# A change to a kernel

A Trainium2 kernel in raw Bass. Each change is traced through the code before it is run; then its result is given, and at the end why.

## The inputs

From the reference program:

~~~python
D_MODEL = 1024
BATCH = 1
SEQ = 512
DEPTH = 1
CHUNK = 64
HEAD_DIM = 64
A_HEADS = 8
A_LEFT_CHUNKS = 8
A_BAND = (A_LEFT_CHUNKS + 1) * CHUNK
A_MAX_REL = 128
B_Q_HEADS = 8
B_KV_HEADS = 2
B_GROUP = B_Q_HEADS // B_KV_HEADS
B_WINDOW = 128
B_BAND_CHUNKS = B_WINDOW // CHUNK
B_BAND = B_BAND_CHUNKS * CHUNK
D_A = A_HEADS * HEAD_DIM
D_BQ = B_Q_HEADS * HEAD_DIM
D_BKV = B_KV_HEADS * HEAD_DIM
N_BRANCH = 2
D_IN = 3 * D_A + D_BQ + 2 * D_BKV + N_BRANCH * D_MODEL
D_FF = ((8 * D_MODEL // 3 + 255) // 256) * 256
ROPE_THETA = 10000.0
RMS_EPS = 1e-6
FFN_RES = 0.5
NEG_INF = -1e30
kernel_name = "hybrid_chunked_relbias_swa_sink_macaron"
_drawn_inputs = setup_inputs
def setup_inputs(seed: int = 0) -> dict:
    key = jax.random.key(seed)
    ks = jax.random.split(key, 16)
    f32 = jnp.float32
    def w(k, shape, fan_in):
        return jax.random.normal(k, shape, f32) * (fan_in ** -0.5)
    def gain(k):
        return 1.0 + 0.02 * jax.random.normal(k, (DEPTH, D_MODEL), f32)
    return {
        "x": jax.random.normal(ks[0], (BATCH, SEQ, D_MODEL), f32),
        "g_ffn1": gain(ks[1]),
        "w_ffn1_gu": w(ks[2], (DEPTH, D_MODEL, 2 * D_FF), D_MODEL),
        "w_ffn1_down": w(ks[3], (DEPTH, D_FF, D_MODEL), D_FF),
        "g_mix": gain(ks[4]),
        "w_in": w(ks[5], (DEPTH, D_MODEL, D_IN), D_MODEL),
        "a_rel_bias": 0.5 * jax.random.normal(ks[6], (DEPTH, A_HEADS, 2 * A_MAX_REL + 1), f32),
        "b_sinks": jax.random.normal(ks[7], (DEPTH, B_Q_HEADS), f32),
        "w_branch_a": w(ks[8], (DEPTH, D_A, D_MODEL), D_A),
        "w_branch_b": w(ks[9], (DEPTH, D_BQ, D_MODEL), D_BQ),
        "w_out": w(ks[10], (DEPTH, D_MODEL, D_MODEL), D_MODEL),
        "g_ffn2": gain(ks[11]),
        "w_ffn2_gu": w(ks[12], (DEPTH, D_MODEL, 2 * D_FF), D_MODEL),
        "w_ffn2_down": w(ks[13], (DEPTH, D_FF, D_MODEL), D_FF),
        "g_final": 1.0 + 0.02 * jax.random.normal(ks[14], (D_MODEL,), f32),
    }
def setup_inputs(seed=0):
    import zlib
    import numpy as np
    out = dict(_drawn_inputs(seed))
    spreads = {}
    factors = {'g_ffn1': 6.101, 'g_mix': 8.0, 'b_sinks': 8.0, 'g_ffn2': 7.181, 'g_final': 2.873}
    for name, (base, spread) in spreads.items():
        noise = np.random.default_rng([zlib.crc32(name.encode()), seed]).standard_normal(out[name].shape)
        drawn = base * np.exp(spread * noise) if base else spread * noise
        out[name] = __import__('jax').numpy.asarray(drawn.astype(out[name].dtype))
    for name, factor in factors.items():
        out[name] = (out[name] * factor).astype(out[name].dtype)
    return out
~~~

## The kernel

This version passes the check below. Parts that the changes do not touch are left out, as marked.

~~~python
from contextlib import ExitStack
import concourse.bass as bass
from concourse import mybir
ALU = mybir.AluOpType
ACT = mybir.ActivationFunctionType
F32 = mybir.dt.float32
F32R = mybir.dt.float32r
P = 128
D = 1024
S = 512
FF = 2816
DK = D // P
FK = FF // P
QT = S // P
CH = 64
HD = 64
HEADS = 8
D_ATT = HEADS * HD
MAX_REL = 128
EPS = 1e-6
SCALE = HD ** -0.5
MASKED = -1e30 / SCALE
CW = 256
GU = FF // CW
DOWN_KB = (6, 5, 6, 5)
# ... lines 26 to 32 stand in the diff
GA0 = KVB0 + 4 * HD
GB0 = GA0 + D
FFN_CHUNKS = 2 * GU + NPAIR * len(DOWN_KB)
C_MIX = FFN_CHUNKS
MIX = [("qa", 0, DK), ("ka", 0, DK), ("va", 0, DK), ("va", 1, DK),
       ("qa", 1, DK), ("ka", 1, DK), ("kvb", 0, DK), ("qb", 0, DK), ("qb", 1, DK)]
for _c in range(NPAIR):
    MIX += [("ga", _c, DK), ("ya", _c, DK // 2)]
for _c in range(NPAIR):
    MIX += [("gb", _c, DK), ("yb", _c, DK // 2)]
N_TILED = len(MIX)
MIX += [("out", _c, DK) for _c in range(NPAIR)]
C_OUT = C_MIX + N_TILED
C_FFN2 = C_MIX + len(MIX)
# ... lines 47 to 54 stand in the diff
NH = 2 * HEADS
def kb_of(c):
    if C_MIX <= c < C_FFN2:
        return MIX[c - C_MIX][2]
    d = c if c < C_MIX else c - C_FFN2
    return DK if d < 2 * GU else DOWN_KB[(d - 2 * GU) % len(DOWN_KB)]
def tile_kind(tau):
    c, m = TILES[tau]
    kind, i, _ = MIX[c]
    if kind == "kvb":
        kind = ("kb", "vb")[m]
    return kind, i, m
def is_partial(tau):
    return tile_kind(tau)[:2] == ("va", 0)
ROPED = [t for t in range(len(TILES)) if tile_kind(t)[0] in ("qb", "kb")]
GATES = [t for t in range(len(TILES)) if tile_kind(t)[0] in ("ga", "gb")]
SCALED = [t for t in range(len(TILES)) if tile_kind(t)[0] in ("qa", "ka", "ga", "gb")]
# ... lines 72 to 84 stand in the diff
            own = [tau % 2]
        banks.append(own)
        start.append([] if (kind, i) == ("va", 1) else [(b, count[b]) for b in own])
        if not is_partial(tau):
            for b in own:
                count[b] += 1
        done.append([(b, count[b]) for b in own])
    return banks, start, done
BANKS, MAY_START, READ = plan_banks()
def scratch_reader(tau):
    def slots(t):
        kind = tile_kind(t)[0]
        return {"qa": {tile_kind(t)[2]}, "ka": {tile_kind(t)[2]}, "ga": {tile_kind(t)[2]}, "gb": {tile_kind(t)[2]},
                "qb": {0, 1}, "kb": {0, 1}}.get(kind, set())
    for t in range(tau - 1, -1, -1):
        if slots(t) & slots(tau):
            if t in GATES:
                return t + 2
            return t
    return None
def ropes(s):
    return [TILES.index(x) for x in FILL[s] if TILES.index(x) in ROPED]
def score_at(s, i):
    return sum(n_keys(s, j)[1] for j in range(i))
def loaded_at(c):
    qb = C_MIX + MIX.index(("qb", 0, DK))
# ... lines 111 to 116 left out
def build(nc, x, g_ffn1, w_ffn1_gu, w_ffn1_down, g_mix, w_in, a_rel_bias, b_sinks, w_branch_a,
# ... lines 118 to 122 left out
    def psum(name, shape):
        return ctx.enter_context(nc.psum_tensor(name, shape, F32))
    def sem(name):
        return ctx.enter_context(nc.semaphore(name))
    with ctx:
        raw = sb(ctx, "raw", [P, 2, DK, CW])
        w_hl = sb(ctx, "w_hl", [P, 2, 2, DK, CW], F32R)
# ... lines 130 to 176 left out
        pj = psum("pj", [P, 4, S])
        ps = psum("ps", [P, 2, S])
        po = psum("po", [P, 2, S])
        raw_in = [sem("raw_in0"), sem("raw_in1")]
        first_in = sem("first_in")
# ... lines 182 to 189 left out
        x_in = [sem(f"x_in{i}") for i in range(NPAIR)]
# ... lines 191 to 201 left out
        h_set = sem("h_set")
# ... lines 203 to 205 left out
        acc_done = sem("acc_done")
        ms_done = sem("ms_done")
        rms_sqrt = sem("rms_sqrt")
        r_done = sem("r_done")
        gate_scaled = sem("gate_scaled")
        silu_done = sem("silu_done")
        gated = sem("gated")
        hid_hi = sem("hid_hi")
        hid_lo = sem("hid_lo")
        h_done = sem("h_done")
        ext_set = sem("ext_set")
        ext_out = sem("ext_out")
# ... lines 218 to 224 stand in the diff
        rope_sum = sem("rope_sum")
        split_hi = sem("split_hi")
        rot_hi = sem("rot_hi")
        gate_tanh = sem("gate_tanh")
        merged_sum = sem("merged_sum")
        merged_lo = sem("merged_lo")
        s_done = sem("s_done")
        s_used = sem("s_used")
        neg_done = sem("neg_done")
        exp_own = sem("exp_own")
        exp_done = sem("exp_done")
        p_done = sem("p_done")
        t_done = sem("t_done")
        pt_hi = sem("pt_hi")
        pt_lo = sem("pt_lo")
        pv_done = sem("pv_done")
        o_hi = sem("o_hi")
        o_lo = sem("o_lo")
        last_down = sem("last_down")
        yt_done = sem("yt_done")
        yt_sq = sem("yt_sq")
        yt_used = sem("yt_used")
        y_done = sem("y_done")
        y_act = sem("y_act")
        out_done = sem("out_done")
        def f32(ap):
# ... lines 251 to 256 stand in the diff
        def wait_used(eng, c):
            if C_MIX <= c < C_OUT:
                eng.wait_ge(tile_done, 2 * (c - C_MIX + 1))
            else:
                eng.wait_ge(used, used_at(c))
        def wait_read(eng, tau):
            for b, n in READ[tau]:
                eng.wait_ge(tile_read[b], n)
        block = ctx.enter_context(nc.Block())
        @block.sync
        def _(sp):
            def load(c, slot, halves):
                if not isinstance(c, int) or c >= 2:
                    sp.wait_ge(lo_done, c - 1)
                for dst, src in halves:
                    sp.dma_start(dst, src).then_inc(raw_in[slot], 16)
            def by_rows(slot, src, kb):
                k = kb // 2
                return [(raw[:, slot, 0:k, :], src[:, 0:k, :]), (raw[:, slot, k:kb, :], src[:, k:kb, :])]
            def load_ffn(c0, w_gu, w_down):
                gu = w_gu[0].rearrange("(k p) n -> p k n", p=P)
                down = w_down[0].rearrange("(k p) n -> p k n", p=P)
                first = 1 if c0 == 0 else 0
                with sp.Fori(first, GU) as p:
                    for j in range(2):
                        slot = (c0 + j) % 2
                        load(p * 2 + (c0 + j), slot,
                             by_rows(slot, gu[:, :, bass.ds(p * CW + j * FF, CW)], DK))
                d0 = c0 + 2 * GU
                with sp.Fori(0, NPAIR) as n:
                    for j, (k0, kb) in enumerate(zip(DOWN_K0, DOWN_KB)):
# ... lines 288 to 305 stand in the diff
            win = w_in[0].rearrange("(k p) n -> p k n", p=P)
            wa = w_branch_a[0].rearrange("(k p) n -> p k n", p=P)
            wb = w_branch_b[0].rearrange("(g t p) n -> g p t n", g=2, t=4)
            wo = w_out[0].rearrange("(k p) n -> p k n", p=P)
            col0 = {"qa": QA0, "ka": KA0, "kvb": KVB0, "ga": GA0, "gb": GB0}
            for n, (kind, i, kb) in enumerate(MIX):
                c = C_MIX + n
                slot = c % 2
                cols = slice(i * CW, (i + 1) * CW)
                if kind == "qb":
                    halves = []
                    for j in range(2):
                        for g in range(2):
                            c1 = QB0 + (2 * i + j + 4 * g) * HD
                            halves.append((raw[:, slot, :, (2 * j + g) * HD:(2 * j + g + 1) * HD],
                                           win[:, :, c1:c1 + HD]))
                elif kind == "va":
                    rows_of = win[:, 4 * i:4 * i + 4, VA0:VA0 + 2 * CW]
                    wide = raw[:, slot, :, :].rearrange("p (k two) n -> p k (two n)", two=2)
                    halves = [(wide[:, 0:2, :], rows_of[:, 0:2, :]), (wide[:, 2:4, :], rows_of[:, 2:4, :])]
                elif kind == "ya":
                    halves = by_rows(slot, wa[:, :, cols], kb)
                elif kind == "yb":
                    halves = [(raw[g * HD:(g + 1) * HD, slot, 0:kb, :], wb[g][:, :, cols]) for g in range(2)]
                elif kind == "out":
                    halves = by_rows(slot, wo[:, :, cols], kb)
                else:
                    c1 = col0[kind] + i * CW
                    halves = by_rows(slot, win[:, :, c1:c1 + CW], kb)
                load(c, slot, halves)
            load_ffn(C_FFN2, w_ffn2_gu, w_ffn2_down)
            for i in range(QT):
                sp.wait_ge(y_act if i % 2 else y_done, i // 2 + 1)
                sp.dma_start(out[0, i * P:(i + 1) * P, :], y[:, i, :]).then_inc(out_done, 16)
            sp.wait_ge(out_done, 16 * QT)
        @block.gpsimd
        def _(pl):
# ... lines 343 to 363 left out
            def rotate(n):
                pl.wait_ge(rope_swap, n + 1)
# ... lines 366 to 369 left out
                pl.wait_ge(rope_cos, n + 1)
# ... lines 371 to 384 left out
            pl.wait_ge(acc_done, 3 * NPAIR)
            pl.dma_start(g_fin[:, :], g_final.partition_broadcast(P)).then_inc(fin_in, 16)
        @block.scalar
        def _(act):
            def split(c, slot, kb):
                act.wait_ge(raw_in[slot], loaded_at(c))
                if c >= 2:
                    wait_used(act, c - 2)
                nc.scalar.activation(w_hl[:, slot, 0, 0:kb, :], raw[:, slot, 0:kb, :],
                                     ACT.Copy).then_inc(hi_done, 1)
            def split_at(c_of, reg, slot, kb):
                per, base = c_of
                act.wait_ge(raw_in[slot], reg * (16 * per) + loaded_at(base))
                act.wait_ge(used, reg * per + used_at(base - 2))
                nc.scalar.activation(w_hl[:, slot, 0, 0:kb, :], raw[:, slot, 0:kb, :],
# ... lines 400 to 406 left out
            def squares(n, pair):
                if n or pair:
                    act.wait_ge(acc_done, NPAIR * n + pair)
                nc.scalar.activation(silu[:, :, :], h[:, 2 * pair:2 * pair + 2, :], ACT.Square).then_inc(sq_pair, 1)
            def preload(func):
                nc.scalar.activation(spare[:, :], eps[:, :], func)
            def root(n):
                preload(ACT.Sqrt)
                act.wait_ge(ms_done, n + 1)
                nc.scalar.activation(r_row[:, :], po[:, 0, :], ACT.Sqrt, bias=eps[:, :],
                                     scale=1.0 / D).then_inc(rms_sqrt, 1)
                if n == 1:
                    nc.scalar.activation(r_col[:, :], po[:, 1, 0:QT], ACT.Sqrt, bias=eps[:, :],
                                         scale=1.0 / D).then_inc(rms_sqrt, 1)
            act.wait_ge(first_in, 16)
            copy_hi(w_hl[:, 0, 0, 0:FIRST_KB, :], raw[:, 0, 0:FIRST_KB, :]).then_inc(first_hi, 1)
            act.wait_ge(gain_set, 1)
            for f in range(DK):
# ... lines 425 to 437 stand in the diff
                    act.wait_ge(gate_scaled, p + (f * GU + 1))
                    nc.scalar.activation(silu[:, :, :], silu[:, :, :], ACT.Silu).then_inc(silu_done, 1)
                def hidden(p):
                    act.wait_ge(gated, p + (f * GU + 1))
                    nc.scalar.activation(hid[:, 0, bass.ds(p * 2, 2), :], work[:, :, :],
                                         ACT.Copy).then_inc(hid_hi, 1)
                split(c0 + 2, c0 % 2, DK)
                root(2 * f)
                gate(0)
                split(c0 + 3, (c0 + 1) % 2, DK)
                hidden(0)
                gate(1)
# ... lines 450 to 455 left out
                split(d0, d0 % 2, DOWN_KB[0])
                hidden(GU - 1)
                for n in range(NPAIR):
                    for j in range(1, 5):
                        c = d0 + 4 * n + j
                        if c < N_CHUNKS:
                            split(c, c % 2, kb_of(c))
                    if f == 0:
                        prepare(1, 2 * n)
                        prepare(1, 2 * n + 1)
                        squares(1, n)
                    elif n:
# ... lines 468 to 471 left out
                for j, i in enumerate((2, 3, 0, 1)):
                    if n or j:
                        act.wait_ge(yt_sq, QT * n + j)
                    if j == 2:
                        act.wait_ge(yt_used, 2 * n + 1)
                    nc.scalar.activation(junk[:, 0:w], turned(n, i), ACT.Square,
                                         accum_out=sumsq[:, i, n:n + 1]).then_inc(yt_sq, 1)
            ffn_act(0, 0)
            def start_chunk(c):
                c += C_MIX + 1
                split(c, c % 2, kb_of(c))
            def evacuate(tau):
# ... lines 484 to 490 stand in the diff
                    copy_hi((qa if kind == "qa" else kk)[:, t, 0, :], scr[:, m, :]).then_inc(split_hi, 1)
                elif kind == "va":
                    act.wait_ge(tile_done, tau + 1)
                    act.wait_ge(r_done, 3)
                    for j in BANKS[tau]:
                        last = nc.scalar.activation(vv[:, :, 0, j, 0:3:2, :],
                                                    pj[:, j, :].rearrange("p (a b d) -> p a b d", a=4, b=2),
                                                    ACT.Copy, scale=r_col[:, j:j + 1])
                    last.then_inc(split_hi, 1)
                elif kind == "vb":
                    act.wait_ge(tile_done, tau + 1)
                    for j in range(QT):
                        last = nc.scalar.activation(vv[:, 0, 0, j, 0:3:2, :],
                                                    bank[:, j * P:(j + 1) * P].rearrange("p (b d) -> p b d", b=2),
# ... lines 505 to 512 stand in the diff
                    last.then_inc(rope_swap, 1)
                elif kind in ("ga", "gb"):
                    act.wait_ge(scaled, SCALED.index(tau) + 1)
                    nc.scalar.activation(scr[:, m, :], scr[:, m, :], ACT.Tanh, scale=0.5).then_inc(gate_tanh, 1)
                elif kind == "yb":
                    n = MERGED.index(tau)
                    act.wait_ge(merged_sum, n + 1)
                    copy_hi(qa[:, t // 2, t % 2, :], sc[:, n % 2, 0:S]).then_inc(split_hi, 1)
            def rotated_hi(tau):
                kind, i, m = tile_kind(tau)
                act.wait_ge(rope_sum, ROPED.index(tau) + 1)
                copy_hi(qb[:, 2 * i + m, 0, :] if kind == "qb" else kk[:, 0, 0, :], scr[:, 0, :]).then_inc(rot_hi, 1)
            def exponentials(s, i, at):
# ... lines 526 to 528 left out
                own = nc.scalar.activation(e, e, ACT.Exp, bias=neg[:, s % 2, i:i + 1],
                                           accum_out=rows[:, s % 2, i:i + 1])
                if s >= HEADS:
                    hq = (s - HEADS) // 2 + 4 * (s % 2)
                    own.then_inc(exp_own, 1)
                    own = nc.scalar.activation(esink[:, s % 2, i:i + 1], sinks[:, hq:hq + 1], ACT.Exp,
                                               bias=neg[:, s % 2, i:i + 1])
                own.then_inc(exp_done, 1)
            def turned_hi(s, i):
# ... lines 538 to 543 left out
                copy_hi(pt[:, 0, j0:j0 + nj, i * P:(i + 1) * P],
                        pj[:, 2 + u % 2, 0:n].rearrange("p (j q) -> p j q", q=P)).then_inc(pt_hi, 1)
# ... lines 546 to 549 left out
            for c, m in BEFORE:
                if m == 0:
                    start_chunk(c)
                if tau == 0:
                    root(1)
                if tau == 2:
                    evacuate(0)
                    evacuate(1)
                if tau >= 2:
                    evacuate(tau)
                tau += 1
            for i in range(QT):
                exponentials(0, i, score_at(0, i))
# ... lines 563 to 575 stand in the diff
                        for x in ropes(s - 1):
                            rotated_hi(x)
                for c, m in FILL[s]:
                    if m == 0:
                        start_chunk(c)
                    evacuate(tau)
                    tau += 1
            output_hi(NH // 2 - 1)
            start_chunk(AFTER[0][0])
            for c, m in AFTER:
                if m == 1:
                    start_chunk(c + 1)
                evacuate(tau)
                tau += 1
            for n in range(NPAIR):
                c = C_OUT + n + 2
                prepare(2, 2 * n)
                prepare(2, 2 * n + 1)
# ... lines 594 to 602 stand in the diff
            act.wait_ge(r_done, 5)
            for i in range(1, QT, 2):
                nc.scalar.activation(y[:, i, :], yg[:, i, :], ACT.Copy, scale=r_col[:, i:i + 1]).then_inc(y_act, 1)
        @block.vector
        def _(ve):
            own = [0]
            def link(ins):
                own[0] += 1
                ins.then_inc(dve, 1)
                ve.wait_ge(dve, own[0])
            def minus_hi(dst, src, hi):
                return nc.vector.tensor_tensor(dst, src, f32(hi), ALU.subtract)
            def split(c, slot, kb):
                ve.wait_ge(hi_done, c + 1)
                minus_hi(w_hl[:, slot, 1, 0:kb, :], raw[:, slot, 0:kb, :],
                         w_hl[:, slot, 0, 0:kb, :]).then_inc(lo_done, 1)
# ... lines 619 to 622 left out
            def sums(n, pair):
                ve.wait_ge(sq_pair, NPAIR * n + pair + 1)
                if pair == 0:
                    nc.vector.tensor_tensor(scr[:, 0, :], silu[:, 0, :], silu[:, 1, :], ALU.add).then_inc(acc_done, 1)
                else:
                    link(nc.vector.tensor_tensor(scr[:, 0, :], scr[:, 0, :], silu[:, 0, :], ALU.add))
                    nc.vector.tensor_tensor(scr[:, 0, :], scr[:, 0, :], silu[:, 1, :], ALU.add).then_inc(acc_done, 1)
                ve.wait_ge(acc_done, NPAIR * n + pair + 1)
            def inverse(n):
                ve.wait_ge(rms_sqrt, n + 1 + (n == 2))
                nc.vector.reciprocal(r_row[:, :], r_row[:, :]).then_inc(r_done, 1)
                if n == 1:
                    ve.wait_ge(rms_sqrt, 3)
                    nc.vector.reciprocal(r_col[:, :], r_col[:, :]).then_inc(r_done, 1)
                ve.wait_ge(r_done, (1, 3, 4)[n])
            ve.wait_ge(gain_t, 1)
            nc.vector.tensor_copy(gains[:, :, :].rearrange("p n k -> p (n k)"), pj[:, 3, 0:3 * DK]).then_inc(gain_set, 1)
            ve.wait_ge(gain_set, 1)
            ve.wait_ge(first_hi, 1)
            minus_hi(w_hl[:, 0, 1, 0:FIRST_KB, :], raw[:, 0, 0:FIRST_KB, :],
                     w_hl[:, 0, 0, 0:FIRST_KB, :]).then_inc(first_lo, 1)
# ... lines 644 to 655 stand in the diff
                near = P + MAX_REL - 1
                nc.vector.tensor_scalar(extrow[:, 0:near], relrow[:, 1:near + 1], 1.0 / SCALE, None,
                                        ALU.mult).then_inc(ext_set, 1)
                link(nc.vector.memset(extrow[:, near:EXT], 1.0 / SCALE))
                nc.vector.tensor_scalar(extrow[:, near:EXT], extrow[:, near:EXT],
                                        relrow[:, 2 * MAX_REL:2 * MAX_REL + 1], None, ALU.mult).then_inc(ext_set, 1)
                ve.wait_ge(ext_out, 16)
            def ffn_dve(c0, f):
                def scale_gate(p, banks=pj):
                    if not isinstance(p, int) or p:
                        ve.wait_ge(gated, p + f * GU)
                    ve.wait_ge(used, p * 2 + used_at(c0))
                    for m in range(2):
                        last = nc.vector.tensor_tensor(silu[:, m, :], banks[:, m, :], r_row[:, :], ALU.mult)
                    last.then_inc(gate_scaled, 1)
                def product(p):
                    ve.wait_ge(silu_done, p + (f * GU + 1))
                    ve.wait_ge(used, p * 2 + used_at(c0 + 1))
                    nc.vector.tensor_tensor(work[:, :, :], silu[:, :, :], pj[:, 2:4, :],
# ... lines 675 to 679 left out
                split(c0 + 2, c0 % 2, DK)
# ... lines 681 to 684 left out
                split(c0 + 3, (c0 + 1) % 2, DK)
                product(0)
                hidden_lo(0)
                scale_gate(1, ps)
                with ve.Fori(1, GU - 1) as p:
                    split(p * 2 + (c0 + 2), c0 % 2, DK)
                    product(p)
                    hidden_lo(p)
                    split(p * 2 + (c0 + 3), (c0 + 1) % 2, DK)
                    scale_gate(p + 1)
                d0 = c0 + 2 * GU
                split(d0, d0 % 2, DOWN_KB[0])
# ... lines 697 to 699 left out
                def add(n):
# ... lines 701 to 703 left out
                    for m in range(2):
# ... lines 705 to 709 left out
                        link(nc.vector.scalar_tensor_tensor(work[:, m, :], pj[:, 2 * (n % 2) + m, :], 0.5,
# ... lines 711 to 713 left out
                for n in range(NPAIR):
                    for j in range(1, 5):
                        c = d0 + 4 * n + j
                        if c < N_CHUNKS:
                            split(c, c % 2, kb_of(c))
# ... lines 719 to 721 left out
                    if f == 0:
                        prepare(1, 2 * n, h[:, 2 * n, :])
                        prepare(1, 2 * n + 1, h[:, 2 * n + 1, :])
                        sums(1, n)
# ... lines 726 to 728 left out
                ve.wait_ge(fin_in, 16)
                for i in range(QT):
                    if i == 2:
                        ve.wait_ge(yt_sq, QT * n + 2)
                    last = nc.vector.tensor_tensor(yg[:, i, at:at + w], turned(n, i), g_fin[:, at:at + w], ALU.mult)
                    if i % 2:
                        last.then_inc(yt_used, 1)
            ffn_dve(0, 0)
            def start_chunk(c):
                c += C_MIX + 1
                split(c, c % 2, kb_of(c))
            def evacuate(tau):
# ... lines 741 to 747 stand in the diff
                    if (before := scratch_reader(tau)) is not None:
                        wait_read(ve, before)
                    ve.wait_ge(tile_done, tau + 1)
                    nc.vector.tensor_tensor(scr[:, m, :], bank, r_row[:, :], ALU.mult).then_inc(scaled, 1)
                if kind in ("qa", "ka"):
                    dst = qa if kind == "qa" else kk
                    ve.wait_ge(split_hi, SPLIT.index(tau) + 1)
                    minus_hi(dst[:, t, 1, :], scr[:, m, :], dst[:, t, 0, :]).then_inc(read, 1)
                elif kind in ("ga", "gb"):
                    ve.wait_ge(gate_tanh, GATES.index(tau) + 1)
                    ve.sem_inc(read, 1)
                elif kind == "va":
                    ve.wait_ge(split_hi, SPLIT.index(tau) + 1)
                    for j in BANKS[tau]:
                        src = pj[:, j, :].rearrange("p (a b d) -> p a b d", a=4, b=2)
                        for b in range(2):
                            last = nc.vector.scalar_tensor_tensor(
                                vv[:, :, 1, j, 2 * b, :], src[:, :, b, :], r_col[:, j:j + 1],
                                f32(vv[:, :, 0, j, 2 * b, :]), ALU.mult, ALU.subtract)
                        last.then_inc(tile_read[j], 1)
                elif kind == "vb":
                    ve.wait_ge(split_hi, SPLIT.index(tau) + 1)
                    for j in range(QT):
                        last = nc.vector.scalar_tensor_tensor(
                            vv[:, 0, 1, j, 0:3:2, :], bank[:, j * P:(j + 1) * P].rearrange("p (b d) -> p b d", b=2),
                            r_col[:, j:j + 1], f32(vv[:, 0, 0, j, 0:3:2, :]), ALU.mult, ALU.subtract)
                    last.then_inc(read, 1)
# ... lines 775 to 781 stand in the diff
                    nc.vector.scalar_tensor_tensor(y_gated[:, t, :], scr[:, m, :], 1.0, bank, ALU.add,
                                                   ALU.mult).then_inc(read, 1)
                elif kind == "yb":
                    n = MERGED.index(tau)
                    if n >= 2:
                        ve.wait_ge(merged_lo, n - 1)
                    ve.wait_ge(tile_done, tau + 1)
                    merged = sc[:, n % 2, 0:S]
                    nc.vector.scalar_tensor_tensor(merged, scr[:, m, :], 1.0, bank, ALU.add,
                                                   ALU.mult).then_inc(read, 1)
                    wait_read(ve, tau)
                    nc.vector.tensor_tensor(merged, merged, y_gated[:, t, :], ALU.add).then_inc(merged_sum, 1)
                    ve.wait_ge(split_hi, SPLIT.index(tau) + 1)
                    minus_hi(pt[:, t // 4, t % 4, :], merged, qa[:, t // 2, t % 2, :]).then_inc(merged_lo, 1)
            def rotated_lo(tau):
                kind, i, m = tile_kind(tau)
                dst = qb[:, 2 * i + m, :, :] if kind == "qb" else kk[:, 0, :, :]
                ve.wait_ge(rot_hi, ROPED.index(tau) + 1)
                minus_hi(dst[:, 1, :], scr[:, 0, :], dst[:, 0, :]).then_inc(tile_read[BANKS[tau][0]], 1)
            def scored(s, i):
# ... lines 802 to 815 left out
                nc.vector.tensor_tensor_reduce(sc[:, s % 2, at:at + n], ps[:, u % 2, 0:n], table, SCALE, MASKED,
# ... lines 817 to 835 left out
            def turned_lo(s, i):
# ... lines 837 to 841 left out
                minus_hi(pt[:, 1, :, :][cut], pj[:, 2 + u % 2, 0:n].rearrange("p (j q) -> p j q", q=P),
# ... lines 843 to 848 left out
            for c, m in BEFORE:
                if m == 0:
                    start_chunk(c)
                if tau == 0:
                    inverse(1)
                if tau == 2:
                    evacuate(0)
                    evacuate(1)
                if tau >= 2:
                    evacuate(tau)
                tau += 1
            for i in range(QT):
                scored(0, i)
            probabilities(0)
# ... lines 863 to 875 stand in the diff
                        for x in ropes(s - 1):
                            rotated_lo(x)
                if s + 1 < NH:
                    probabilities(s + 1)
                for c, m in FILL[s]:
                    if m == 0:
                        start_chunk(c)
                    evacuate(tau)
                    tau += 1
            output_lo(NH // 2 - 1)
            start_chunk(AFTER[0][0])
            for c, m in AFTER:
                if m == 1:
                    start_chunk(c + 1)
                evacuate(tau)
                tau += 1
            for n in range(NPAIR):
                c = C_OUT + n + 2
                wait_used(ve, C_OUT + n)
                for m in range(2):
                    k = 2 * n + m
                    nc.vector.scalar_tensor_tensor(h[:, k, :], pj[:, 2 * (n % 2) + m, :], 0.5, h[:, k, :], ALU.mult,
# ... lines 898 to 901 left out
                sums(2, n)
                split(c, c % 2, kb_of(c))
# ... lines 904 to 913 left out
        def _(pe):
# ... lines 915 to 927 left out
            nc.tensor.transpose(pj[:, 3, 0:3 * DK], grow[:, :], ident[0:3 * DK, 0:3 * DK]).then_inc(gain_t, 1)
            def turn_x(f):
                if f % 2 == 0:
                    pe.wait_ge(x_in[f // 2], 16)
                if f >= 4:
                    pe.wait_ge(h_set, f - 3)
# ... lines 934 to 939 left out
            def ffn_pe(c0, f, xn_ready):
                def gate(p, ready=None, banks=pj[:, 0:2, :]):
# ... lines 942 to 945 left out
                    project(banks, c0 % 2, DK, of_xn, ready=ready).then_inc(used, 1)
                def up(p, ready=None):
# ... lines 948 to 950 left out
                    project(pj[:, 2:4, :], (c0 + 1) % 2, DK, of_xn, ready=ready).then_inc(used, 1)
                gate(0, xn_ready)
                up(0, lambda k: mean_square(2 * f) if k == (0 if f else DK // 2) else None)
                gate(1, banks=ps[:, 0:2, :])
# ... lines 955 to 959 left out
                for n in range(NPAIR):
                    pair = 2 * (n % 2)
                    for j, (k0, kb) in enumerate(zip(DOWN_K0, DOWN_KB)):
# ... lines 963 to 968 left out
                        elif n == 0:
# ... lines 970 to 979 left out
                        project(pj[:, pair:pair + 2, :], c % 2, kb, lambda xh, k, k0=k0: hid[:, xh, k0 + k, :],
                                start=j == 0, stop=j == 3).then_inc(used, 1)
            def finish_down(c, kb, k0):
                for m in range(2):
                    for k in range(kb):
                        if m == 1 and k == 3:
                            turn_back(len(LAST) - 2)
                        for wh, xh in PRODUCTS:
                            last = nc.tensor.matmul(pj[:, 2 + m, :], w_hl[:, c % 2, wh, k, m * P:(m + 1) * P],
# ... lines 989 to 991 left out
            def mean_square(n):
                pe.wait_ge(acc_done, NPAIR * (n + 1))
# ... lines 994 to 1010 left out
            def first_ready(k):
                if k == 0:
                    pe.wait_ge(first_lo, 1)
                elif k == FIRST_KB:
# ... lines 1015 to 1020 left out
            def tile(tau):
                c, m = TILES[tau]
                kind, i, mm = tile_kind(tau)
                slot = (C_MIX + c) % 2
                if m == 0:
                    pe.wait_ge(lo_done, C_MIX + c + 1)
                for b, n in MAY_START[tau]:
                    if n:
                        pe.wait_ge(tile_read[b], n)
                kb = MIX[c][2]
                if kind == "va":
                    w = w_hl[:, slot, :, :, :].rearrange("p h (k two) n -> p h k (two n)", two=2)
                    for t in BANKS[tau]:
                        for k in range(4):
                            for xh, wh in PRODUCTS:
                                last = nc.tensor.matmul(pj[:, t, :], xn[:, xh, 4 * i + k, t * P:(t + 1) * P],
                                                        w[:, wh, k, :], start=i == 0 and k == 0 and (xh, wh) == (0, 0),
# ... lines 1038 to 1044 stand in the diff
                            for xh, wh in PRODUCTS:
                                last = nc.tensor.matmul(bank[:, t * P:(t + 1) * P], xn[:, xh, k, t * P:(t + 1) * P],
                                                        w_hl[:, slot, wh, k, P:2 * P],
                                                        start=k == 0 and (xh, wh) == (0, 0),
                                                        stop=k == kb - 1 and (xh, wh) == PRODUCTS[-1])
                    last.then_inc(tile_done, 1)
                    return
                if kind == "ya" and m == 0 and i == 0:
                    pe.wait_ge(o_lo, 4)
                if kind == "yb" and m == 0 and i == 0:
                    pe.wait_ge(o_lo, 8)
                moving = {"ya": lambda xh, k: qa[:, k, xh, :], "yb": lambda xh, k: qb[:, k, xh, :]}.get(kind, of_xn)
                for k in range(kb):
                    for wh, xh in PRODUCTS:
                        last = nc.tensor.matmul(bank, w_hl[:, slot, wh, k, m * P:(m + 1) * P], moving(xh, k),
                                                start=k == 0 and (wh, xh) == (0, 0),
                                                stop=k == kb - 1 and (wh, xh) == PRODUCTS[-1])
                last.then_inc(tile_done, 1)
            def first_tiles():
                pe.wait_ge(lo_done, C_MIX + 1)
                for k in range(DK):
# ... lines 1066 to 1068 left out
                    for m in range(2):
                        for wh, xh in PRODUCTS:
                            last = nc.tensor.matmul(pj[:, m, :], w_hl[:, C_MIX % 2, wh, k, m * P:(m + 1) * P],
                                                    xn[:, xh, k, :], start=k == 0 and (wh, xh) == (0, 0),
                                                    stop=k == DK - 1 and (wh, xh) == PRODUCTS[-1])
                        if k == DK - 1:
                            last.then_inc(tile_done, 1)
            def wait_tiles(kinds, tile_of=None):
                for tau in range(len(TILES)):
                    kind, i, m = tile_kind(tau)
                    if kind in kinds and not is_partial(tau) and (tile_of is None or tile_of == 2 * i + m):
                        wait_read(pe, tau)
            def scores(s, i):
                b = s >= HEADS
                t, a = (s % HEADS) // 2, s % 2
                q, kt = (qb, 0) if b else (qa, t)
                r = slice(a * HD, (a + 1) * HD)
                if i == 0 and a == 0:
                    wait_tiles(["qb"] if b else ["qa", "ka"], t)
                    if s == HEADS:
                        wait_tiles(["kb"])
                u = QT * s + i
                first, n = n_keys(s, i)
                if u >= 2:
                    pe.wait_ge(s_used, u - 1)
                for qh, kh in PRODUCTS:
                    last = nc.tensor.matmul(ps[:, u % 2, 0:n], q[r, t, qh, i * P:(i + 1) * P],
                                            kk[r, kt, kh, first:first + n],
                                            start=(qh, kh) == (0, 0), stop=(qh, kh) == PRODUCTS[-1])
                last.then_inc(s_done, 1)
            def transposes(s, i):
                u = QT * s + i
                _, n = n_keys(s, i)
                at = score_at(s, i)
                pe.wait_ge(p_done, u + 1)
                if u >= 2:
                    pe.wait_ge(pt_lo, u - 1)
                for j in range(n // P):
                    last = nc.tensor.transpose(pj[:, 2 + u % 2, j * P:(j + 1) * P],
# ... lines 1108 to 1138 left out
            for s in range(NH):
                for i in range(QT):
                    if s + 1 < NH:
                        scores(s + 1, i)
                    if s == 0 and i == 0:
                        wait_read(pe, TILES.index(FIRST[0]))
                    transposes(s, i)
                for _tile in FILL[s]:
# ... lines 1147 to 1154 left out
            for n in range(NPAIR):
                c = C_OUT + n
                pair = 2 * (n % 2)
                pe.wait_ge(lo_done, c + 1)
                if n == 0:
                    wait_read(pe, len(TILES) - 4)
                    wait_read(pe, len(TILES) - 3)
                if n >= 2:
                    pe.wait_ge(h_done, DK + 2 * n - 2)
                project(pj[:, pair:pair + 2, :], c % 2, DK,
# ... lines 1165 to 1172 left out
_INS = ["x", "g_ffn1", "w_ffn1_gu", "w_ffn1_down", "g_mix", "w_in", "a_rel_bias", "b_sinks", "w_branch_a",
# ... lines 1174 to 1195 left out
~~~

## The check

Each version is built for the chip and then run in the instruction-level simulator with its race detector on. The run must end, and the outputs must be finite and agree with the reference within bounds. A version can fail by a data race, a semaphore race, a deadlock, NaN or inf, wrong values, a read of memory that it has not written, or a refusal by the build. The simulator fills memory that was never written with NaN and refuses most reads of bytes that still belong to an earlier tile. The race detector takes semaphore waits and drains, with what follows from them, as order. Queue order serves between TensorE's matmuls and transposes, except in the row-tile case below; on another engine it does not order a compute instruction's write after an earlier compute instruction's read, whatever the distance. It also counts as data races, when nothing orders them, two engines on one PSUM bank and 32-partition quadrant, reads included; two matmuls from different row tiles of one tiling mode into one bank and quadrant; and two Pool instructions in which different Q7 cores both read or both write the same 16 partitions, the cores being counted from each operand's start partition. A wait on an engine's compute instruction covers its earlier compute instructions. Most reads of SBUF or PSUM bytes last written under another tensor's name are refused, padding included.

## Change 1, to the kernel above

~~~diff
--- before.py
+++ after.py
@@ -26,7 +26,7 @@
 DOWN_K0 = (0, 6, 11, 17)
 NPAIR = D // CW
 EXT = S + P
-FIRST_KB = DK // 2
+FIRST_KB = 2
 PRODUCTS = ((0, 0), (0, 1), (1, 0))
 QA0, KA0, VA0, QB0 = 0, D_ATT, 2 * D_ATT, 3 * D_ATT
 KVB0 = 4 * D_ATT
@@ -47,8 +47,9 @@
 N_CHUNKS = C_FFN2 + FFN_CHUNKS
 BEFORE = [(c, m) for c in range(3) for m in range(2)]
 FIRST = [(3, 0), (3, 1)]
-FILL = [[(4, 0), (4, 1)], [(5, 0), (5, 1)], [(6, 0), (6, 1)], [(7, 0)], [(7, 1)], [(8, 0)], [(8, 1)]]
-FILL += [[(_c, 0), (_c, 1)] for _c in range(9, 18)]
+FILL = [[(4, 0), (4, 1)], [(5, 0), (5, 1)], [(6, 0), (6, 1)], [(7, 0)], [(7, 1)], [(8, 0)], [(8, 1)], [(9, 0)]]
+_rest = [(c, m) for c in range(9, 18) for m in range(2)][1:]
+FILL += [_rest[n:n + 2] for n in range(0, 14, 2)] + [_rest[14:]]
 AFTER = [(c, m) for c in range(18, N_TILED) for m in range(2)]
 TILES = BEFORE + FIRST + [x for f in FILL for x in f] + AFTER
 LAST = [(0, 2 * P), (2 * P, 2 * P), (4 * P, 2 * P), (6 * P, P), (7 * P, P)]
@@ -72,13 +73,13 @@
 SPLIT = [t for t in range(len(TILES)) if tile_kind(t)[0] not in ("ga", "gb", "ya", "qb", "kb") and not is_partial(t)]
 MERGED = [t for t in range(len(TILES)) if tile_kind(t)[0] == "yb"]
 def plan_banks():
-    banks, start, done, count = [], [], [], [0] * 4
+    banks, start, done, count = [], [], [], [0] * 6
     for tau in range(len(TILES)):
         kind, i, m = tile_kind(tau)
         if kind == "va":
             own = [2 - 2 * m, 3 - 2 * m]
         elif tau < len(BEFORE):
-            own = [tau % 4]
+            own = [tau] if tau < 2 else [tau + 2]
         elif tau >= len(TILES) - len(AFTER):
             own = [(tau - len(TILES)) % 4]
         else:
@@ -218,7 +219,7 @@
         bias_in = sem("bias_in")
         bias_ready = sem("bias_ready")
         tile_done = sem("tile_done")
-        tile_read = [sem(f"tile_read{b}") for b in range(4)]
+        tile_read = [sem(f"tile_read{b}") for b in range(6)]
         scaled = sem("scaled")
         rope_swap = sem("rope_swap")
         rope_cos = sem("rope_cos")
@@ -251,6 +252,9 @@
             return ap.bitcast(F32)
         def start_bank(f):
             return (ps, po)[f % 4 // 2][:, f % 2, :]
+        def bank_of(tau):
+            b = BANKS[tau][0]
+            return ps[:, b - 4, :] if b >= 4 else pj[:, b, :]
         def turned(n, i):
             _, w = LAST[n]
             return (ps if n == len(LAST) - 1 else po)[:, i // 2, (i % 2) * w:(i % 2 + 1) * w]
@@ -288,18 +292,17 @@
                         slot = (d0 + j) % 2
                         load(n * 4 + (d0 + j), slot,
                              by_rows(slot, down[:, k0:k0 + kb, bass.ds(n * CW, CW)], kb))
+            gu1 = w_ffn1_gu[0].rearrange("(k p) n -> p k n", p=P)
+            sp.dma_start(raw[:, 0, 0:FIRST_KB, :], gu1[:, 0:FIRST_KB, 0:CW]).then_inc(first_in, 16)
             sp.dma_start(ident[:, :], identity).then_inc(ident_in, 16)
             for n, g in enumerate((g_ffn1, g_mix, g_ffn2)):
                 sp.dma_start(grow[n * DK:(n + 1) * DK, :], g[0].rearrange("(k p) -> k p", p=P)).then_inc(ident_in, 16)
             x_cols = x[0].rearrange("(t p) n -> p t n", p=P)
-            gu1 = w_ffn1_gu[0].rearrange("(k p) n -> p k n", p=P)
-            chunk0 = by_rows(0, gu1[:, :, 0:CW], DK)
             chunk1 = by_rows(1, gu1[:, :, FF:FF + CW], DK)
-            sp.dma_start(*chunk0[0]).then_inc(first_in, 16)
             for n in range(NPAIR):
                 sp.dma_start(xin[:, :, n * CW:(n + 1) * CW], x_cols[:, :, n * CW:(n + 1) * CW]).then_inc(x_in[n], 16)
                 if n == 1:
-                    sp.dma_start(*chunk0[1]).then_inc(raw_in[0], 16)
+                    sp.dma_start(raw[:, 0, FIRST_KB:DK, :], gu1[:, FIRST_KB:DK, 0:CW]).then_inc(raw_in[0], 16)
             for half in chunk1:
                 sp.dma_start(*half).then_inc(raw_in[1], 16)
             load_ffn(0, w_ffn1_gu, w_ffn1_down)
@@ -425,13 +428,17 @@
                 act.wait_ge(xt_done, f + 1)
                 nc.scalar.activation(xn[:, 0, f, :], start_bank(f), ACT.Copy, scale=gains[:, 0, f:f + 1]).then_inc(xn_hi, 1)
                 copy_hi(h[:, f, :], start_bank(f)).then_inc(h_set, 1)
-                if f == 2:
+                if f == 1:
                     act.wait_ge(raw_in[0], loaded_at(0))
                     copy_hi(w_hl[:, 0, 0, FIRST_KB:DK, :], raw[:, 0, FIRST_KB:DK, :]).then_inc(hi_done, 1)
-            split(1, 1, DK)
+                elif f == 3:
+                    act.wait_ge(h_set, 4)
+                    squares(0, 0)
+                elif f == 5:
+                    split(1, 1, DK)
             act.wait_ge(ones_set, 2)
-            for pair in range(NPAIR):
-                act.wait_ge(h_set, 2 * pair + 2)
+            act.wait_ge(h_set, DK)
+            for pair in range(1, NPAIR):
                 squares(0, pair)
             def ffn_act(c0, f):
                 def gate(p):
@@ -484,7 +491,7 @@
                 kind, i, m = tile_kind(tau)
                 if is_partial(tau):
                     return
-                bank = pj[:, BANKS[tau][0], :]
+                bank = bank_of(tau)
                 t = 2 * i + m
                 if kind in ("qa", "ka"):
                     act.wait_ge(scaled, SCALED.index(tau) + 1)
@@ -505,8 +512,7 @@
                                                     ACT.Copy, scale=r_col[:, j:j + 1])
                     last.then_inc(split_hi, 1)
                 elif kind in ("qb", "kb"):
-                    act.wait_ge(tile_done, tau + 1)
-                    wait_read(act, scratch_reader(tau))
+                    act.wait_ge(rope_cos, ROPED.index(tau) + 1)
                     for q in range(4):
                         o = q ^ 1
                         last = copy_hi(scr[32 * q:32 * q + 32, 1, :], bank[32 * o:32 * o + 32, :])
@@ -563,13 +569,15 @@
             for c, m in FIRST:
                 if m == 0:
                     start_chunk(c)
-                evacuate(tau)
+                    evacuate(tau)
                 tau += 1
             for s in range(NH):
                 for i in range(QT):
                     turned_hi(s, i)
                     if s + 1 < NH:
                         exponentials(s + 1, i, score_at(s + 1, i))
+                    if s == 0 and i == 1:
+                        evacuate(tau - 1)
                     if s and i == 1:
                         if s % 2 == 0:
                             output_hi(s // 2 - 1)
@@ -594,9 +602,9 @@
                 squares(2, n)
                 split(c, c % 2, kb_of(c))
             ffn_act(C_FFN2, 1)
+            preload(ACT.Sqrt)
             last_squares(len(LAST) - 2)
             last_squares(len(LAST) - 1)
-            preload(ACT.Sqrt)
             act.wait_ge(dve_sumsq, 1)
             nc.scalar.activation(neg[:, 0, :], rows[:, 0, :], ACT.Sqrt, bias=eps[:, :],
                                  scale=1.0 / D).then_inc(rms_sqrt, 1)
@@ -644,12 +652,15 @@
             for f in range(DK):
                 ve.wait_ge(h_set, f + 1)
                 prepare(0, f, h[:, f, :])
-                if f == 2:
+                if f == 1:
                     ve.wait_ge(hi_done, 1)
                     minus_hi(w_hl[:, 0, 1, FIRST_KB:DK, :], raw[:, 0, FIRST_KB:DK, :],
                              w_hl[:, 0, 0, FIRST_KB:DK, :]).then_inc(lo_done, 1)
-            split(1, 1, DK)
-            for pair in range(NPAIR):
+                elif f == 4:
+                    sums(0, 0)
+                elif f == 5:
+                    split(1, 1, DK)
+            for pair in range(1, NPAIR):
                 sums(0, pair)
             def bias_rows():
                 ve.wait_ge(consts_in, 16 * 2)
@@ -741,7 +752,7 @@
                 kind, i, m = tile_kind(tau)
                 if is_partial(tau):
                     return
-                bank = pj[:, BANKS[tau][0], :]
+                bank = bank_of(tau)
                 read = tile_read[BANKS[tau][-1]]
                 t = 2 * i + m
                 if kind in ("qa", "ka", "ga", "gb"):
@@ -775,7 +786,7 @@
                 elif kind in ("qb", "kb"):
                     n = ROPED.index(tau)
                     ve.wait_ge(cs_scaled, 2)
-                    ve.wait_ge(rope_swap, n + 1)
+                    ve.wait_ge(tile_done, tau + 1)
                     nc.vector.tensor_tensor(scr[:, 0, :], bank, cs[:, 0, :], ALU.mult).then_inc(rope_cos, 1)
                 elif kind == "ya":
                     ve.wait_ge(tile_done, tau + 1)
@@ -863,13 +874,15 @@
             for c, m in FIRST:
                 if m == 0:
                     start_chunk(c)
-                evacuate(tau)
+                    evacuate(tau)
                 tau += 1
             for s in range(NH):
                 for i in range(QT):
                     if s + 1 < NH:
                         scored(s + 1, i)
                     turned_lo(s, i)
+                    if s == 0 and i == 1:
+                        evacuate(tau - 1)
                     if s and i == 1:
                         if s % 2 == 0:
                             output_lo(s // 2 - 1)
@@ -1038,7 +1051,7 @@
                                                         stop=i == 1 and k == 3 and (xh, wh) == PRODUCTS[-1])
                     last.then_inc(tile_done, 1)
                     return
-                bank = pj[:, BANKS[tau][0], :]
+                bank = bank_of(tau)
                 if kind == "vb":
                     for t in range(QT):
                         for k in range(kb):
~~~

### Trace

1. Hunks in order.
 - `FIRST_KB` goes from 4 to 2: the split of chunk 0 in `raw`/`w_hl` slot 0.
 - `FILL` is regrouped: (9,0) alone at s=7, then pairs, and three tiles at s=15.
 - `plan_banks`: `count` grows to 6; BEFORE tiles with tau 2, 3 move from pj banks 2, 3 to numbers 4, 5.
 - `tile_read` gets six semaphores.
 - `bank_of` maps 4, 5 to `ps[:, 0]`, `ps[:, 1]`.
 - The sync queue issues chunk 0's first rows ahead of `ident`.
 - ACT prologue: the second part of chunk 0 at f=1, `squares(0, 0)` at f=3, `split(1, 1, DK)` at f=5.
 - ACT evacuation: `bank_of`; rope tiles wait on `rope_cos`.
 - ACT FIRST: tile 7 is evacuated at s=0, i=1. `preload(ACT.Sqrt)` moves earlier.
 - DVE prologue matches ACT's; DVE rope waits on `tile_done`; DVE FIRST is split the same way.
 - PE `tile` uses `bank_of`.

2. `FIRST_KB`. Rows 0:2 arrive under `first_in`, rows 2:8 under `raw_in[0]`; each is still one DMA of 16, so `loaded_at(0)` keeps its count. ACT copies 0:2 after `first_in` and 2:8 after `raw_in[0]`; DVE's two `minus_hi` slices use the same names. `first_ready` tests `k == FIRST_KB`. Closed.

3. Prologue order. Can ACT and DVE block each other? ACT f=3: `h_set` reaches 4 through its own copies, then `squares(0, 0)` has no `acc_done` wait. DVE f=4 waits `h_set` 5, then `sums(0, 0)` waits `sq_pair` 1, already issued on ACT before f=4. At f=5 ACT performs `split(1, 1, DK)`, giving `hi_done` 2; DVE waits for 2 at its own f=5. `turn_x(4..7)` needs `h_set` 1..4. `squares(0, 1)` waits `acc_done` 1, so silu is not overwritten under DVE's read. The skipped `ones_set` wait precedes only a Square of `h`, which uses no ones. No cycle.

4. `FILL`. There are 8 entries first; `_rest` has 17 tiles: 7 pairs (14) plus 3, so 16 entries in all. Tile order and tau are unchanged; FILL tiles keep bank tau % 2. ya (10,0) is still at s=8, after `output_lo(3)` at s=8, i=1, so `o_lo` 4 is reachable. For [(11,1),(12,0)], both ACT and DVE evacuate (11,1) before `start_chunk(12)`, which needs chunk 11's two `tile_done` counts; PE issues (11,1) first. For s=15, (16,1), (17,0), (17,1) run the same way. Closed.

5. Rope swap of order. DVE now writes `scr[:, 0, :]` after `tile_done` alone; formerly ACT waited for the scratch reader. Is DVE's earlier read of scr ordered? Take qb at s=4: the previous reader is `rotated_lo` at s=4, i=1. DVE later runs `scored(5, 2)`, and before the FILL `probabilities(5)`. `turned_lo(4, 3)` should follow ACT's `turned_hi(4, 3)`, which ACT issues after `exponentials(5, 2)`, which uses `neg` from `scored(5, 2)`. A wait covers earlier instructions, so the read would be covered, though the wait lines are left out. For kb at s=2 the readers are the qa/ka splits, covered the same way. ACT's write of `scr[:, 1]` follows `rope_cos`, so DVE's older reads are covered, and the older Pool reads are covered by ACT's own `rope_sum` wait in `rotated_hi`. DVE and ACT now read the bank one after the other. No fault printed here.

6. Tile 7 late. ACT and DVE both reach `evacuate(7)` at s=0, i=1, before FILL[0]; `SPLIT` order 6, 7, 8 holds. Tile 8 (bank 0) waits `tile_read[0]`, which tile 7's DVE work raises before PE's FILL[0] needs it. Closed.

7. The va tiles. Tile 4 takes banks 2, 3 with count 0, hence no wait. Is FFN1's last down product, in pj 2, 3, already read? `first_tiles` consumes all eight xn blocks; xn blocks 6 and 7 come from `h` after `add(3)` read those banks. The wait inside `first_tiles` is left out, but these blocks could not be read otherwise. Tile 5 waits `tile_read[0]` and `[1]` at 1. Tiles 6, 7 continue with `start` false. Banks 2, 3 then have count 1, used through `READ`, not constants.

8. Tiles 2 and 3 in ps. ka (1,0) is written to `ps[:, 0]`, ka (1,1) to `ps[:, 1]`. DVE reads each with `tensor_tensor(scr[:, m, :], bank, r_row[:, :], ALU.mult)` and raises `tile_read[4]` and `tile_read[5]` after each tile's `minus_hi`. The next PE writer of ps is `scores(0, i)` into `ps[:, u % 2, 0:n]`. What frees each bank?

9. `scores(0, 0)`, u=0: i=0 and a=0, so `wait_tiles(["qa", "ka"], t)` with t=0. The filter is `tile_of == 2 * i + m`, so only tau 0 (qa, m=0) and tau 2 (ka, m=0) match. The waits are `tile_read[0] >= 1` and `tile_read[4] >= 1`. `ps[:, 0]` is safe.

10. `scores(0, 1)`, u=1: `if u >= 2` is false, and `if i == 0 and a == 0` is false, so there is no wait. It writes `ps[:, 1]`, which DVE reads for tile 3. On DVE, `evacuate(3)` comes after `evacuate(2)`: `tile_read[4]` reaching 1 says only that tile 2's split is complete; tile 3's read of `ps[:, 1]` starts later. Nothing in `scores` waits `tile_read[5]`.

11. Does another PE wait cover it? Tile 4 needs chunk 2's `lo_done`, split at `start_chunk(1)`, ahead of DVE's `evacuate(0)`. Tile 5 needs tiles 0 and 1 only. Tile 6 waits `lo_done` for chunk 3, which DVE splits in `start_chunk(2)` at tau=4, after `evacuate(3)`; that would cover the read, but only if tile 6 stands before `scores(0, 1)` on PE.

12. PE's order between BEFORE, `scores(0, *)` and FIRST stands in left-out lines. The printed consumers show it indirectly: ACT and DVE run `exponentials(0, i)` and `scored(0, i)`, then FIRST's `start_chunk`/`evacuate`. Scores ahead of tiles 6, 7 matches that order. The passing code kept tiles out of ps, so it had no need of such a wait. PSUM access by PE and DVE in one bank and quadrant needs a semaphore: the Trainium skill's PSUM page says the hardware neither arbitrates nor stalls.

13. Remaining: `preload(ACT.Sqrt)` ahead of `last_squares` writes only `spare`; harmless. `bank_of` for FILL and AFTER tiles still gives pj. TensorE and DVE may both address `ps`, so the operands are legal.

14. Weighing: steps 2 to 7 close or show no printed fault. Step 10 leaves DVE's read of ka tile 3 in `ps[:, 1]` unordered against the write by `scores(0, 1)`, since the wait filters to t=0 and reaches only `tile_read[4]`. The reservation is the unseen PE order; tile 6 first would close it. The forecast is a PSUM data race.

Verdict before the run: it fails with a data race (chance of passing: 27 in 100).

### Result

The version failed with a data race.

~~~text
PsumBankConflict: PSUM bank conflict (core 0): PE WRITE(ps) and the earlier DVE READ(ps) both use PSUM bank 5, partitions 0-31, and nothing orders them: the earlier instruction is DVE instruction #146 and engine PE is only synchronized with DVE instructions through #145.
Prior Instruction I-1614 : DVE TensorTensor wait:S[tile_done]>=4 out=[dt.float32@scr_set+512:[[1024, 128], [1, 512]]] in=[dt.float32@ps_set+512:[[1024, 128], [1, 512]], dt.float32@r_row_set:[[512, 128], [1, 512]]] op=AluOpType.mult  update:S[scaled]++1
Current Instruction I-3757 :  PE Matmult out=[dt.float32@ps_set+512:[[1024, 128], [1, 256]]] in=[dt.float32r@kk_set:[[4096, 64], [1, 256]], dt.float32r@qa_set+128:[[4096, 64], [1, 128]]] start_tensor_calc=True stop_tensor_calc=False tile_size=(64, 128) tile_position=(0, 0) 
~~~

## Trying a fix

Step 10 found it. The prior DVE instruction #146 is tile 3's multiply, reading `ps_set+512`; the PE write there is `scores(0, 1)`, ordered only through #145. Moving BEFORE tiles into `ps` set it off. PE must wait for `READ[3]` before u=1; u=0 already waits for tile 2.

~~~diff
--- before.py
+++ after.py
@@ -1105,4 +1105,6 @@
                 if u >= 2:
                     pe.wait_ge(s_used, u - 1)
+                elif u == 1:
+                    wait_read(pe, TILES.index((1, 1)))
                 for qh, kh in PRODUCTS:
                     last = nc.tensor.matmul(ps[:, u % 2, 0:n], q[r, t, qh, i * P:(i + 1) * P],
~~~

`wait_read` gives `tile_read[5] >= 1`, raised by tile 3's `minus_hi`, which comes after the bank read on DVE. Tile 3's evacuation needs only `tile_done` 4 and ACT's split, neither of which depends on `scores(0, 1)`, so no cycle arises. No count changes. The remaining risk is a later fault, likeliest around the reordered rope scratch or the late tile 7, whose surrounding PE lines are partly left out. Chance of passing: 83 in 100.

The patched version passed the check.

The run bears the cause out: with the added wait the check passes, though the patched version was not run on a chip. The wait cures the fault. It holds `scores(0, 1)`, and what PE issues after it, until tile 3's evacuation is done, and keeps the move into `ps`. The forecast's "needs only `tile_done` 4 and ACT's split" is false: DVE also runs `wait_read(ve, before)` for tile 1; no cycle follows, since DVE itself raised that count in `evacuate(1)`. That no cycle arises also rests on PE issuing tile 3 before `scores(0, 1)`, which stands in left-out lines; the run ended, so that order holds.

## Why change 1 failed

TensorE and VectorE may not use one PSUM bank and quadrant unordered; the rule comes from the message and the Trainium skill's PSUM page. Before the change tiles 2 and 3 lay in pj banks 2 and 3, away from the scores. A chip is exposed too: the page gives an error and wrong reads on overlap, and an early write could replace the ka values.

The trace in hindsight. The forecast was right, by the real cause. Step 10 decided it; steps 8 and 9 supply the bank mapping and the filter, and their recount holds.

One sentence of step 10 is too wide: it says nothing in `scores` waits `tile_read[5]`, yet `scores(2, 0)`, with t = 1, matches tile 3 in `wait_tiles` and waits for it, though only after the u = 1 write. Step 5's "after `tile_done` alone" leaves out `ve.wait_ge(cs_scaled, 2)`, which still stands before the write, and step 14's "reaches only `tile_read[4]`" leaves out `tile_read[0]`, which step 9 names; neither slip touches the cause.

Step 12 rested on left-out lines for PE's order. The result settles that doubt: had PE passed tile 6's `lo_done` wait, `start_chunk(2)` would have ordered it after `evacuate(3)`, yet the check found PE's order ending just before the read. Steps 5 and 7 also rested on left-out waits. The patched version passed the check, so the checker found no race there. The trace named no second fault.

To carry over. When tiles move into a PSUM buffer that a later pipeline also writes, check the pipeline's first use of each bank: a guard that starts at the third use leaves both first writes to other waits, which must reach the last reader of each bank.
